# A change to a kernel

A Trainium2 kernel in raw Bass. Each change is traced through the code before it is run; then its result is given, and at the end why.

## The inputs

From the reference program:

~~~python
D_MODEL = 1024
BATCH = 1
SEQ = 128
DEPTH = 2
DEC_BATCH = 1
DEC_SEQ = 256
PAST_LEN = 128
GRID_W = 64
N_EVEN = (DEPTH + 1) // 2
N_ODD = DEPTH // 2
HEAD_DIM = 64
ML_HEADS = 4
ML_DK = 128
ML_DV = 128
ML_CHUNK = 64
WIN_Q_HEADS = 8
WIN_KV_HEADS = 2
WIN_GROUP = WIN_Q_HEADS // WIN_KV_HEADS
WIN = 128
WIN_BLOCK = 128
MLA_HEADS = 8
MLA_NOPE = 64
MLA_ROPE = 32
MLA_V = 64
MLA_Q_LORA = 256
MLA_KV_LORA = 128
NAT_HEADS = 8
NAT_ROWS = 8
NAT_COLS = 16
N_GROUPS = 4
EXPERTS_PER_GROUP = 8
N_EXPERTS = N_GROUPS * EXPERTS_PER_GROUP
TOP_K = 2
EXPERT_FF = 512
MOE_BLOCK = 128
Q_BLOCK = 128
ROPE_BASE = 10000.0
EPS = 1e-6
EVEN_SPLITS = (ML_HEADS * ML_DK, ML_HEADS * ML_DK, ML_HEADS * ML_DV, ML_HEADS * ML_DV, 4 * ML_HEADS,
               WIN_Q_HEADS * HEAD_DIM, WIN_KV_HEADS * HEAD_DIM, WIN_KV_HEADS * HEAD_DIM)
EVEN_IN = sum(EVEN_SPLITS)
EVEN_MIX = ML_HEADS * ML_DV + WIN_Q_HEADS * HEAD_DIM
ODD_IN = sum(ODD_SPLITS)
~~~

The reference program's inputs, by name, type and shape:

~~~text
x_prompt: float32 [1, 128, 1024]
x_sample: float32 [1, 256, 1024]
state_ml_c: float32 [1, 1, 2, 4, 128, 128]
state_ml_n: float32 [1, 1, 2, 4, 128]
state_ml_m: float32 [1, 1, 2, 4]
cache_win_k: float32 [1, 1, 128, 2, 64]
cache_win_v: float32 [1, 1, 128, 2, 64]
cache_mla_ckv: float32 [1, 1, 128, 128]
cache_mla_kpe: float32 [1, 1, 128, 32]
cache_nat_k: float32 [1, 1, 128, 8, 64]
cache_nat_v: float32 [1, 1, 128, 8, 64]
c: float32 [1, 1024]
c_ctx: float32 [1024]
ada_w: float32 [2, 1024, 6144]
ada_b: float32 [2, 6144]
norm1_g: float32 [2, 1024]
norm2_g: float32 [2, 1024]
even_w_in: float32 [1, 1024, 2832]
ml_gate_b: float32 [1, 16]
ml_out_g: float32 [1, 128]
win_q_g: float32 [1, 64]
win_k_g: float32 [1, 64]
win_sink: float32 [1, 8]
even_w_out: float32 [1, 1024, 1024]
odd_w_in: float32 [1, 1024, 1952]
mla_q_a_g: float32 [1, 256]
mla_kv_a_g: float32 [1, 128]
mla_w_q_up: float32 [1, 256, 768]
mla_w_kv_up: float32 [1, 128, 1024]
mla_q_g: float32 [1, 96]
mla_k_g: float32 [1, 96]
nat_q_g: float32 [1, 64]
nat_k_g: float32 [1, 64]
nat_rpb: float32 [1, 8, 15, 31]
odd_w_out: float32 [1, 1024, 1024]
moe_w_group: float32 [2, 1024, 4]
moe_b_group: float32 [2, 4]
moe_w_expert: float32 [2, 1024, 32]
moe_b_expert: float32 [2, 32]
moe_w_gate: float32 [2, 32, 1024, 512]
moe_w_up: float32 [2, 32, 1024, 512]
moe_w_down: float32 [2, 32, 512, 1024]
~~~

## The kernel

This version passes the check below. Parts that the changes do not touch are left out, as marked.

~~~python
from contextlib import ExitStack, contextmanager
import numpy as np
import concourse.bass as bass
from concourse import mybir
F32 = mybir.dt.float32
I32 = mybir.dt.int32
U32 = mybir.dt.uint32
ALU = mybir.AluOpType
ACT = mybir.ActivationFunctionType
AX = mybir.AxisListType.X
P = 128
D = 1024
KC = D // P
NT = 3
SEQ, LAT = 128, 256
TOK = SEQ + LAT
GRID_W = 64
EPS = 1e-6
BIG = 1e30
N_EXP, N_GRP, PER_GRP, FF = 32, 4, 8, 512
HEADS, HD = 8, 64
ML_H, ML_D = 4, 128
MLA_QK, MLA_NOPE, MLA_ROPE = 96, 64, 32
RING = 6
# ... lines 25 to 45 left out
        at, w = CONST[name]
# ... lines 47 to 85 left out
        self.sem = ctx.enter_context(nc.semaphore(name))
        self.base = self.made = 0
    def adds(self, n):
        self.made += n
        return n
    def at(self, n):
        return self.base + n
    def now(self):
        return self.base + self.made
# ... lines 95 to 110 left out
class Trunk:
    def __init__(self, nc, ctx, I, O):
        self.nc, self.ctx, self.I, self.O = nc, ctx, I, O
        self.counters = {}
        sb = self.sb
# ... lines 116 to 119 left out
        self.ps = ctx.enter_context(nc.psum_tensor("ps", [P, 8, 512], F32))
# ... lines 121 to 124 left out
        self.mod_dram = dram("mod_rows", (2, 2, 6 * D))
        self.raw_dram = dram("raw_mod_rows", (2, 6 * D))
        self.h_dram = dram("h_rows", (TOK, D))
        self.y_dram = dram("expert_rows", (2 * TOK, D))
    def sb(self, ctx, name, shape, dt=F32):
        return ctx.enter_context(self.nc.sbuf_tensor(name, shape, dt))
    def counter(self, name):
        if name not in self.counters:
            self.counters[name] = Counter(self.nc, self.ctx, name)
        return self.counters[name]
    def c(self, name, parts=P):
        at, w = CONST[name]
        return self.const[0:parts, at:at + w]
    @contextmanager
    def loop(self, engine, start, end):
        before = {name: s.made for name, s in self.counters.items()}
# ... lines 141 to 151 left out
    def load_unit(self, sp, u, i=0):
        slot = u % RING
        if u >= RING:
            sp.wait_ge(self.unit_used.sem, u - RING + 1 + i * RING)
        if self.units[u][0] == "experts":
# ... lines 157 to 159 left out
            src = self.expert_source(l, e + 2 * i, part)
            dst = self.ring[:, slot, :].rearrange("p (c n) -> p c n", c=KC if part < 2 else FF // P)
        else:
            src, _ = self.units[u]
            dst = self.unit(u)
        sp.dma_start(dst, src).then_inc(self.landed[slot].sem, 16)
    def expert_source(self, l, e, part):
        w = self.I[("moe_w_gate", "moe_w_up", "moe_w_down")[part]][l]
        one = w[bass.ds(e, 1)]
# ... lines 169 to 171 left out
    def load_ahead(self, sp, first, end):
        if first == 0:
            for u in range(min(RING, len(self.units))):
                self.load_unit(sp, u)
        for u in range(first + RING, min(end + RING, len(self.units))):
            self.load_unit(sp, u)
    def used_at(self, u, i=0):
        return u + 1 + i * RING
    def landing(self, u):
        return self.landed[u % RING].sem
    def landed_at(self, u, i=0):
        return (u // RING + 1 + i) * 16
def spread(ap, parts=P):
    return ap.partition_broadcast(parts)
class Modulated:
    def __init__(self, T, columns):
        self.T, self.columns = T, columns
    def scalars(self, c, t):
        g = min(t, 1)
        return self.columns[:, 1, g, c:c + 1], self.columns[:, 0, g, c:c + 1]
    def scalar(self, out, src, c, t):
        scale, shift = self.scalars(c, t)
        return self.T.nc.scalar.activation(out, src, ACT.Identity, bias=shift, scale=scale)
    def vector(self, out, src, c, t):
        scale, shift = self.scalars(c, t)
        return self.T.nc.vector.tensor_scalar(out, src, scale, shift, ALU.mult, ALU.add)
    def copy_out(self, engine, turns, hT, modulate, parity, first=0, end=None):
        for g in range(first, len(turns.groups) if end is None else end):
            if g % 2 == parity:
                t, half = divmod(g, 2)
                engine.wait_ge(turns.done.sem, turns.done.at(g + 1))
                for k in range(4):
                    c = 4 * half + k
                    ins = modulate(hT[:, c, t * P:(t + 1) * P], turns.bank(g)[:, k * P:(k + 1) * P], c, t)
                ins.then_inc(turns.copied[parity].sem, turns.copied[parity].adds(1))
class Turns:
    BANKS = 2
    def __init__(self, T, groups):
        self.T, self.groups = T, groups
        self.done = T.counter("turned")
# ... lines 212 to 214 left out
    def tensor(self, pe, first=0, end=None):
        T = self.T
        for g in range(first, len(self.groups) if end is None else end):
# ... lines 218 to 223 left out
            for k, s in enumerate(sources):
                rows, cols = s.shape[0], int(np.prod(s.shape[1:]))
                ins = T.nc.tensor.transpose(self.bank(g)[0:cols, k * rows:(k + 1) * rows], s,
                                            T.c("ident")[0:rows, 0:rows])
            ins.then_inc(self.done.sem, self.done.adds(1))
# ... lines 229 to 235 left out
    def copy_out(self, engine, copy, parity, first=0, end=None):
        for g in range(first, len(self.groups) if end is None else end):
            if g % 2 == parity:
                sources, out, _ = self.groups[g]
                rows, cols = sources[0].shape[0], int(np.prod(sources[0].shape[1:]))
                engine.wait_ge(self.done.sem, self.done.at(g + 1))
                src = self.bank(g)[0:cols, 0:rows * len(sources)]
                if len(out.shape) == 3:
                    src = src.rearrange("p (k r) -> p k r", k=len(sources))
                copy(out, src).then_inc(self.copied[parity].sem, self.copied[parity].adds(1))
MOD_UNITS = 6 * D // 512
WIN_MOD = 5
class Modulation:
    BUFFERS = 4
    def __init__(self, T, ctx, first, start, end, banks):
        self.T, self.first, self.start, self.end, self.banks = T, first, start, end, banks
        self.rows = T.sb(ctx, f"mod{start}_rows", [2, self.BUFFERS, 512])
        self.copied = T.counter("mod_copied")
        self.stored = [T.counter(f"mod_stored{i}") for i in range(self.BUFFERS)]
    def tensor(self, pe, n, chunks=range(KC)):
        T, u = self.T, self.first + n
# ... lines 257 to 267 left out
    def scalar(self, act, n):
        T, k = self.T, n - self.start
        stored, row = self.stored[k % self.BUFFERS], self.rows[:, k % self.BUFFERS, :]
# ... lines 271 to 273 left out
        act.copy(row, T.ps[0:2, self.banks[k], :]).then_inc(self.copied.sem, self.copied.adds(1))
# ... lines 275 to 277 left out
        for stored in self.stored:
            act.wait_ge(stored.sem, stored.now())
class FinishModulation:
    HALF = 3 * D
    def __init__(self, T, ctx):
        self.T = T
        self.rows, self.bias, self.gain = (T.sb(ctx, "finish_" + n, [2, w])
                                           for n, w in (("rows", self.HALF), ("bias", self.HALF), ("gain", D)))
        self.loaded, self.done, self.stored = (T.counter("finish_" + n) for n in ("loaded", "done", "stored"))
    def load(self, pool, half):
        T, I = self.T, self.T.I
        cols = slice(half * self.HALF, (half + 1) * self.HALF)
        if half:
            pool.wait_ge(self.stored.sem, self.stored.at(16))
        for dst, src in ((self.rows, T.raw_dram[:, cols]), (self.bias, spread(I["ada_b"][1, cols], 2)),
                         (self.gain, spread(I[("norm1_g", "norm2_g")[half]][1], 2))):
            pool.dma_start(dst[:, :], src).then_inc(self.loaded.sem, self.loaded.adds(16))
    def finish(self, pool, half):
        T, nc = self.T, self.T.nc
        rows, bias, gain = self.rows[:, :], self.bias[:, :], self.gain[:, :]
        pool.wait_ge(self.loaded.sem, self.loaded.at(48 * (half + 1)))
        nc.gpsimd.tensor_tensor(rows, rows, bias, ALU.add).then_inc(self.done.sem, self.done.adds(1))
        pool.wait_ge(self.done.sem, self.done.now())
        scale = rows[:, D:2 * D]
        nc.gpsimd.tensor_scalar(scale, scale, 1.0, None, ALU.add).then_inc(self.done.sem, self.done.adds(1))
        pool.wait_ge(self.done.sem, self.done.now())
        nc.gpsimd.tensor_tensor(scale, scale, gain, ALU.mult).then_inc(self.done.sem, self.done.adds(1))
        pool.wait_ge(self.done.sem, self.done.now())
        pool.dma_start(T.mod_dram[1, :, half * self.HALF:(half + 1) * self.HALF], rows).then_inc(
            self.stored.sem, self.stored.adds(16))
def stage_modulation(T, first):
    nc, I = T.nc, T.I
    with ExitStack() as ctx:
        ce = T.sb(ctx, "ce", [P, 2, KC])
        rows = T.sb(ctx, "even_rows", [2, 6 * D])
        bias = T.sb(ctx, "even_bias", [2, 6 * D])
        gain = T.sb(ctx, "even_gain", [2, 2, D])
        loads, exp, silu = T.counter("loads_act"), T.counter("act_done"), T.counter("dve_done")
        bias_in, row_done, stored = T.counter("bias_in"), T.counter("row_done"), T.counter("stored_act")
        const_in = T.counter("const_in")
        block = ctx.enter_context(nc.Block())
        @block.sync
# ... lines 320 to 327 stand in the diff
            act.dma_start(T.cond[:, 1, :], I["c"][0].rearrange("(p c) -> p c", c=KC)).then_inc(loads.sem, loads.adds(16))
            act.dma_start(bias[:, :], spread(I["ada_b"][0], 2)).then_inc(bias_in.sem, bias_in.adds(16))
            for k, name in enumerate(("norm1_g", "norm2_g")):
                act.dma_start(gain[:, k, :], spread(I[name][0], 2)).then_inc(bias_in.sem, bias_in.adds(16))
            act.wait_ge(loads.sem, loads.at(32))
            act.activation(ce[:, :, :], T.cond[:, :, :], ACT.Exp, scale=-1.0).then_inc(exp.sem, exp.adds(1))
            act.wait_ge(T.unit_used.sem, T.used_at(first))
            act.dma_start(T.const[:, :], I["const"]).then_inc(const_in.sem, const_in.adds(16))
            act.dma_start(T.x[:, 0, :], I["x_prompt"][0]).then_inc(const_in.sem, const_in.adds(16))
            act.dma_start(T.x[:, 1:3, :], I["x_sample"][0].rearrange("(t p) d -> p t d", p=P)).then_inc(
                const_in.sem, const_in.adds(16))
            act.wait_ge(row_done.sem, row_done.at(MOD_UNITS + 2))
            act.dma_start(T.mod_dram[0], rows[:, :]).then_inc(stored.sem, stored.adds(16))
# ... lines 341 to 343 left out
        def _(dve):
# ... lines 345 to 352 left out
            for n in range(MOD_UNITS):
                dve.wait_ge(T.unit_used.sem, T.used_at(first + n))
                cols = slice(n * 512, n * 512 + 512)
                nc.vector.tensor_tensor(rows[:, cols], T.ps[0:2, n % 2, :], bias[:, cols], ALU.add).then_inc(
                    row_done.sem, row_done.adds(1))
            dve.wait_ge(row_done.sem, row_done.at(MOD_UNITS))
            for k, at in ((0, D), (1, 4 * D)):
                r = rows[:, at:at + D]
# ... lines 361 to 363 left out
        def _(pe):
            pe.wait_ge(silu.sem, silu.at(3))
            for n in range(MOD_UNITS):
# ... lines 367 to 375 left out
def stage_projection(T, l, first, z):
# ... lines 377 to 379 left out
    with ExitStack() as ctx:
        columns = T.sb(ctx, f"columns{l}", [P, 2, 2, KC])
        h = T.sb(ctx, f"h{l}", [P, 2, D])
        hT = T.sb(ctx, f"hT{l}", [P, KC, TOK])
        stat = T.sb(ctx, f"stat{l}", [P, 2, NT])
        loads, squares, rstd, row = T.counter("loads_act"), T.counter("squares"), T.counter("rstd"), T.counter("rows")
        product, out = T.counter("product"), (T.counter("z_act"), T.counter("z_dve"))
        groups = []
        for t in range(NT):
            for k in range(2):
                src = [h[:, t % 2, c::KC] for c in range(4 * k, 4 * k + 4)]
                ready = (row, t + 1) if k == 0 else None
                groups.append((src, hT[:, 4 * k:4 * k + 4, t * P:(t + 1) * P], ready))
        turns = Turns(T, groups)
        modulated = Modulated(T, columns)
        block = ctx.enter_context(nc.Block())
        def z_out(engine, copy, parity):
            for e in range(n_units * NT):
                if e % 2 != parity:
                    continue
                n, t = divmod(e, NT)
                cols = min(512, total - n * 512)
                if t < NT - 1:
                    engine.wait_ge(product.sem, product.at(n * (NT - 1) + t + 1))
                else:
                    engine.wait_ge(T.unit_used.sem, T.used_at(first + n))
# ... lines 406 to 411 stand in the diff
            for g in range(2):
                act.dma_start(columns[:, :, g, :],
                              T.mod_dram[l, g, 0:2 * D].rearrange("(k p c) -> p k c", k=2, c=KC)).then_inc(
                                  loads.sem, loads.adds(16))
            for t in range(NT):
                if t >= 1:
                    act.wait_ge(squares.sem, squares.at(t))
                act.activation(hT[:, 0:KC, 0:P], T.x[:, t, :].rearrange("p (c n) -> p c n", c=KC),
                                          ACT.Square, accum_out=stat[:, 0, t:t + 1]).then_inc(squares.sem, squares.adds(1))
            act.wait_ge(squares.sem, squares.at(NT))
            act.wait_ge(loads.sem, loads.at(32))
            modulated.copy_out(act, turns, hT, modulated.scalar, 0)
# ... lines 424 to 443 stand in the diff
            z_out(dve, nc.vector.tensor_copy, 1)
        @block.tensor
        def _(pe):
            turns.tensor(pe)
            turns.wait_all(pe)
            for n in range(n_units):
                cols = min(512, total - n * 512)
                pe.wait_ge(T.landing(first + n), T.landed_at(first + n))
                for t in range(NT):
# ... lines 453 to 455 left out
                    for c in range(KC):
                        ins = nc.tensor.matmul(T.ps[:, 4 + e % 4, 0:cols], hT[:, c, t * P:(t + 1) * P],
# ... lines 458 to 463 left out
def stage_output(T, l, first, mix):
    nc = T.nc
    with ExitStack() as ctx:
        mixT = T.sb(ctx, f"mixT{l}", [P, KC, TOK])
        part = T.sb(ctx, f"part{l}", [P, 2, 512])
        gate = T.sb(ctx, f"gate{l}", [P, 2, D])
        loads = T.counter("loads_act")
        product, used, steps = T.counter("product"), T.counter("row_done"), T.counter("dve_done")
        groups = [([mix[:, t, c::KC] for c in range(4 * k, 4 * k + 4)],
                   mixT[:, 4 * k:4 * k + 4, t * P:(t + 1) * P], None) for t in range(NT) for k in range(2)]
        turns = Turns(T, groups)
        block = ctx.enter_context(nc.Block())
        @block.sync
        def _(sp):
            T.load_ahead(sp, first, first + 2)
        @block.scalar
        def _(act):
            act.dma_start(gate[:, :, :], spread(T.mod_dram[l, :, 2 * D:3 * D])).then_inc(loads.sem, loads.adds(16))
            turns.copy_out(act, nc.scalar.copy, 0)
        @block.vector
        def _(dve):
            turns.copy_out(dve, nc.vector.tensor_copy, 1)
            dve.wait_ge(loads.sem, loads.at(16))
            for e in range(2 * NT):
# ... lines 488 to 492 left out
                cols = slice(n * 512, n * 512 + 512)
# ... lines 494 to 517 left out
class Attention:
    def __init__(self, T, ctx, name, groups):
        self.T, self.groups = T, groups
# ... lines 521 to 526 left out
        self.shift = T.sb(ctx, name + "_shift", [P, n])
# ... lines 528 to 530 left out
        names = ("score", "shift", "prob", "turn", "out", "sink_in", "sink_out", "group")
# ... lines 532 to 535 left out
        T, nc, n = self.T, self.T.nc, len(self.units)
# ... lines 537 to 568 left out
    def copy_out(self, engine, copy, u):
        if 0 <= u < len(self.units):
            keys = self.units[u][1].shape[1]
            engine.wait_ge(self.s_turn.sem, self.s_turn.at(u + 1))
            if u >= 2:
                engine.wait_ge(self.s_out.sem, self.s_out.at(u - 1))
            copy(self.probT[:, u % 2, 0:keys], self.T.ps[:, 2 + u % 2, 0:keys]).then_inc(self.copied[u % 2].sem, self.copied[u % 2].adds(1))
    def sinks(self):
        return [g for g in range(len(self.groups)) if self.groups[g][2] is not None]
    def scalar(self, act):
        nc, n = self.T.nc, len(self.units)
        for i in range(n + 3):
            if i < n:
                q, k, _, mask, scale = self.units[i]
# ... lines 583 to 586 left out
                src = self.T.ps[:, i % 2, 0:keys] if mask is None else self.masked[:, i % 2, 0:keys]
                act.activation(self.prob[:, i % 2, 0:keys], src, ACT.Exp, bias=self.shift[:, i:i + 1],
                                              scale=scale, accum_out=self.sum[:, i:i + 1]).then_inc(self.s_prob.sem, self.s_prob.adds(1))
# ... lines 590 to 596 left out
    def vector(self, dve):
        nc, T, n = self.T.nc, self.T, len(self.units)
        steps = T.counter("dve_done")
        for i in range(n + 3):
            if i < n:
                g, h = self.place(i)
                q, k, _, mask, scale = self.units[i]
# ... lines 604 to 618 left out
                if sink is None:
                    nc.vector.tensor_scalar(self.shift[:, i:i + 1], top, -scale, None, ALU.mult).then_inc(self.s_shift.sem, self.s_shift.adds(1))
# ... lines 621 to 645 left out
def stage_window(T, first, z, mix):
    nc, I, O = T.nc, T.I, T.O
    qk_heads = 10
    with ExitStack() as ctx:
        sq = mix[:, :, 0:qk_heads * HD]
        rot = z[:, 1:3, WQ0:WQ0 + qk_heads * HD]
        stat = T.sb(ctx, "win_stat", [P, 2, NT * qk_heads])
# ... lines 653 to 658 left out
        loads, squares, sums, rstd = T.counter("loads_act"), T.counter("squares"), T.counter("sums"), T.counter("rstd")
        steps, ready, rotated, stored = (T.counter("dve_done"), T.counter("rows"), T.counter("pool_done"),
                                         T.counter("stored_act"))
# ... lines 662 to 671 left out
        turns = Turns(T, groups)
        att_groups = []
        for t in range(NT):
            units = []
            for h in range(HEADS):
                kv = h // 4
                rows = slice(kv * HD, kv * HD + HD)
# ... lines 679 to 693 left out
        def _(act):
            for dst, src in ((gains[:, 0, :], spread(I["win_q_g"][0])), (gains[:, 1, :], spread(I["win_k_g"][0])),
# ... lines 696 to 698 left out
                act.dma_start(dst, src).then_inc(loads.sem, loads.adds(16))
            act.activation(sq[:, :, :], qk, ACT.Square).then_inc(squares.sem, squares.adds(1))
# ... lines 701 to 711 left out
        def _(pool):
            pool.wait_ge(sums.sem, sums.at(1))
            nc.gpsimd.tensor_scalar(stat[:, 0, :], stat[:, 0, :], 1.0 / HD, EPS, ALU.mult, ALU.add).then_inc(rstd.sem, rstd.adds(1))
            pool.wait_ge(rstd.sem, rstd.now())
            nc.gpsimd.tensor_tensor(stat[:, 1, :], stat[:, 0, :], T.c("half")[:, 0:NT * qk_heads], ALU.pow).then_inc(rstd.sem, rstd.adds(1))
# ... lines 717 to 722 left out
        def _(dve):
            dve.wait_ge(squares.sem, squares.at(1))
            nc.vector.reduce_sum(stat[:, 0, :].rearrange("p (t h) -> p t h", t=NT),
                                         sq[:, :, :].rearrange("p t (h d) -> p t h d", d=HD), AX).then_inc(sums.sem, sums.adds(1))
            dve.wait_ge(loads.sem, loads.at(5 * 16))
            nc.vector.tensor_scalar(sink[:, HEADS:], sink[:, 0:HEADS], -1.0, None, ALU.mult).then_inc(steps.sem, steps.adds(1))
            dve.wait_ge(steps.sem, steps.now())
            dve.wait_ge(rstd.sem, rstd.at(2))
# ... lines 731 to 756 left out
def rope(T, dve, x, swapped, straight, straight_ready, heads, width, done):
    nc, steps = T.nc, T.counter("dve_done")
    q = width // 4
    for t in range(2):
        src = x[:, t].rearrange("p h (a b d) -> p h a b d", a=2, b=2)
        dst = swapped[:, t, 0:heads * width].rearrange("p (h a b d) -> p h a b d", h=heads, a=2, b=2)
# ... lines 763 to 771 left out
    ins.then_inc(done.sem, done.adds(1))
def stage_mlstm(T, first, z, mix):
    nc, I, O = T.nc, T.I, T.O
# ... lines 775 to 777 left out
    with ExitStack() as ctx:
        sb = lambda name, shape: T.sb(ctx, "ml_" + name, shape)
# ... lines 780 to 796 left out
        stat = sb("stat", [P, 2, NT * ML_H])
        gain = sb("gain", [P, ML_D])
        squares_at = z[:, :, 0:512]
        loads, steps, act_steps, pool_steps = (T.counter("loads_act"), T.counter("dve_done"), T.counter("act_done"),
                                               T.counter("pool_done"))
        gates_turned, gates_in, logs, rows = (T.counter("ml_" + n) for n in ("gates_turned", "gates_in", "logs", "rows"))
# ... lines 803 to 806 left out
        stored, v_in, squares, sums, rstd = (T.counter("stored_act"), T.counter("ml_v"), T.counter("squares"),
# ... lines 808 to 813 left out
        turns = Turns(T, groups)
# ... lines 815 to 891 left out
            nc.gpsimd.tensor_tensor(stat[:, 1, :], stat[:, 0, :], T.c("half")[:, 0:NT * ML_H], ALU.pow).then_inc(rstd.sem, rstd.adds(1))
        @block.vector
        def _(dve):
# ... lines 895 to 959 left out
            for i in range(len(pairs) + 2):
                if i < len(pairs):
# ... lines 962 to 969 left out
                    for slot, (s, t) in enumerate(tiles[0:3] + [tiles[3 + d]]):
# ... lines 971 to 976 left out
                        done = log_d if slot == 3 else steps
# ... lines 978 to 1085 left out
def stage_mla_heads(T, z, mix, qT, kT, v):
    nc, I, O = T.nc, T.I, T.O
    QW, KVW = HEADS * MLA_QK, HEADS * 2 * HD
    with ExitStack() as ctx:
        sb = lambda name, shape: T.sb(ctx, "mla_" + name, shape)
        k = sb("k", [P, 4, QW])
        stat = sb("stat", [P, 2, 6])
# ... lines 1093 to 1105 left out
        loads, steps, pool_steps = T.counter("loads_act"), T.counter("dve_done"), T.counter("pool_done")
        squares, sums, rstd, normed = T.counter("squares"), T.counter("sums"), T.counter("rstd"), T.counter("normed")
        straight, ready, product = T.counter("straight"), T.counter("rows"), T.counter("product")
        out = (T.counter("z_act"), T.counter("z_dve"))
        stored = T.counter("stored_act")
# ... lines 1111 to 1120 left out
        turns = Turns(T, groups)
# ... lines 1122 to 1124 left out
        def products_out(engine, copy, parity):
            for e, (what, t, half) in enumerate(jobs):
# ... lines 1127 to 1130 left out
                if what == "q":
                    copy(q[:, t, half * 384:(half + 1) * 384], bank[:, 0:384]).then_inc(out[parity].sem, out[parity].adds(1))
                else:
                    both = bank.rearrange("p (h n) -> p h n", h=4)
                    heads = slice(4 * half, 4 * half + 4)
                    copy(k_heads[:, t, heads, 0:HD], both[:, :, 0:HD]).then_inc(T.counter("aside").sem, 1)
# ... lines 1137 to 1140 left out
        def _(act):
            for dst, src in ((g_qa, spread(I["mla_q_a_g"][0])), (g_kv, spread(I["mla_kv_a_g"][0])),
# ... lines 1143 to 1147 left out
                act.dma_start(dst, src).then_inc(loads.sem, loads.adds(16))
            act.activation(q_room[:, 0:NT * 384].rearrange("p (t n) -> p t n", t=NT), low, ACT.Square).then_inc(squares.sem, squares.adds(1))
# ... lines 1150 to 1154 left out
            act.activation(q_room[:, 0:NT * QW].rearrange("p (t n) -> p t n", t=NT), q, ACT.Square).then_inc(squares.sem, squares.adds(1))
# ... lines 1156 to 1158 left out
            act.activation(k_room[:, 0:4 * QW].rearrange("p (t n) -> p t n", t=4), k[:, :, :], ACT.Square).then_inc(squares.sem, squares.adds(1))
# ... lines 1160 to 1168 left out
        def power(pool, s, ready_at, scales):
            pool.wait_ge(sums.sem, sums.at(ready_at))
            for cols, n in scales:
                nc.gpsimd.tensor_scalar(s[:, 0, cols], s[:, 0, cols], 1.0 / n, EPS, ALU.mult, ALU.add).then_inc(rstd.sem, rstd.adds(1))
                pool.wait_ge(rstd.sem, rstd.now())
            width = s.shape[2]
            nc.gpsimd.tensor_tensor(s[:, 1, :], s[:, 0, :], T.c("half")[:, 0:width], ALU.pow).then_inc(rstd.sem, rstd.adds(1))
        @block.gpsimd
        def _(pool):
            power(pool, stat, 2, ((slice(0, 3), 256), (slice(3, 6), P)))
            pool.wait_ge(loads.sem, loads.at(9 * 16))
# ... lines 1180 to 1188 left out
        def _(dve):
            dve.wait_ge(squares.sem, squares.at(1))
            sq = q_room[:, 0:NT * 384].rearrange("p (t n) -> p t n", t=NT)
            nc.vector.reduce_sum(stat[:, 0, 0:3], sq[:, :, 0:256], AX).then_inc(sums.sem, sums.adds(1))
            nc.vector.reduce_sum(stat[:, 0, 3:6], sq[:, :, 256:384], AX).then_inc(sums.sem, sums.adds(1))
            dve.wait_ge(loads.sem, loads.at(9 * 16))
            dve.wait_ge(rstd.sem, rstd.at(3))
# ... lines 1196 to 1201 left out
            nc.vector.tensor_copy(stat[:, 0, 0:1], stat[:, 1, 0:1]).then_inc(normed.sem, normed.adds(1))
            turns.copy_out(dve, nc.vector.tensor_copy, 1, 0, 3)
            products_out(dve, nc.vector.tensor_copy, 1)
            for n, (x, tiles, s, room, g, last) in enumerate((
                    (q_heads, NT, stat_q, q_room, 0, 3), (k_heads, 4, stat_k, k_room, 1, 5))):
                dve.wait_ge(squares.sem, squares.at(2 + n))
                nc.vector.reduce_sum(s[:, 0, :].rearrange("p (t h) -> p t h", t=tiles),
                                             room[:, 0:tiles * QW].rearrange("p (t h d) -> p t h d", t=tiles, h=HEADS), AX).then_inc(sums.sem, sums.adds(1))
                dve.wait_ge(rstd.sem, rstd.at(5 + 2 * n))
# ... lines 1211 to 1264 left out
def stage_neighbourhood(T, z, mix):
    nc, I, O = T.nc, T.I, T.O
    ROWS, RPB_COLS = LAT // GRID_W, 31
    with ExitStack() as ctx:
        sb = lambda name, shape: T.sb(ctx, "nat_" + name, shape)
# ... lines 1270 to 1273 left out
        stat = sb("stat", [P, 2, 2, NT * HEADS])
        loads, tables, steps = T.counter("loads_act"), T.counter("loads_pool"), T.counter("dve_done")
        squares, sums, rstd, ready = T.counter("squares"), T.counter("sums"), T.counter("rstd"), T.counter("rows")
        zeroed, stored = T.counter("pool_done"), T.counter("stored_act")
# ... lines 1278 to 1283 left out
        for j in range(4):
            at = slice(NK0 + j * P, NK0 + (j + 1) * P)
            groups.append(([z[:, 0, at], kc[:, j * P:(j + 1) * P], z[:, 1, at], z[:, 2, at]], kT[:, j, :],
                           (loads, 4 * 16) if j == 0 else None))
        turns = Turns(T, groups)
        att_groups = []
        for t in range(NT):
            units = []
            for h in range(HEADS):
                rows = slice((h % 2) * HD, (h % 2) * HD + HD)
                k = key_order(kT[rows, h // 2, :])[min(t, 1)]
# ... lines 1295 to 1297 left out
                units.append((qT[rows, h // 2, t * P:(t + 1) * P], k, values, mask, HD ** -0.5))
# ... lines 1299 to 1302 left out
        def _(act):
            for dst, src in ((gains[:, 0, :], spread(I["nat_q_g"][0])), (gains[:, 1, :], spread(I["nat_k_g"][0])),
                             (kc[:, :], I["cache_nat_k"][0, 0].rearrange("s h d -> s (h d)")),
                             (vc[:, :], I["cache_nat_v"][0, 0].rearrange("s h d -> s (h d)"))):
                act.dma_start(dst, src).then_inc(loads.sem, loads.adds(16))
            for n in range(2):
                act.activation(room[n], parts[n], ACT.Square).then_inc(squares.sem, squares.adds(1))
            turns.copy_out(act, nc.scalar.copy, 0)
# ... lines 1311 to 1315 left out
        def _(sp):
            rpb = I["nat_rpb"]
            for h in range(HEADS):
                for r in range(ROWS):
                    first = (h * 15 + 7 - r) * RPB_COLS + 15 - (GRID_W - 1)
                    src = bass.AP(tensor=rpb.tensor, offset=rpb.offset + first,
                                  ap=[[1, GRID_W], [RPB_COLS, ROWS], [1, GRID_W]])
                    part = slice((r % 2) * GRID_W, (r % 2 + 1) * GRID_W)
                    dst = bias[part, r // 2, h, P:].rearrange("p (k c) -> p k c", k=ROWS)
                    sp.dma_start(dst, src).then_inc(tables.sem, tables.adds(16))
        @block.gpsimd
        def _(pool):
            nc.gpsimd.memset(bias[:, :, :, 0:P], 0.0).then_inc(zeroed.sem, zeroed.adds(1))
            pool.wait_ge(sums.sem, sums.at(2))
            flat = stat[:, :, :, :].rearrange("p a b n -> p a (b n)")
            nc.gpsimd.tensor_scalar(flat[:, 0, :], flat[:, 0, :], 1.0 / HD, EPS, ALU.mult, ALU.add).then_inc(rstd.sem, rstd.adds(1))
            pool.wait_ge(rstd.sem, rstd.now())
            nc.gpsimd.tensor_tensor(flat[:, 1, :], flat[:, 0, :], T.c("half")[:, 0:2 * NT * HEADS], ALU.pow).then_inc(rstd.sem, rstd.adds(1))
        @block.vector
        def _(dve):
            for n in range(2):
                dve.wait_ge(squares.sem, squares.at(n + 1))
                nc.vector.reduce_sum(stat[:, 0, n, :].rearrange("p (t h) -> p t h", t=NT), heads(room[n]), AX).then_inc(sums.sem, sums.adds(1))
            dve.wait_ge(rstd.sem, rstd.at(2))
            dve.wait_ge(loads.sem, loads.at(4 * 16))
            for n in range(2):
                x = heads(parts[n])
                each = stat[:, 1, n, :].rearrange("p (t h) -> p t h", t=NT).unsqueeze(3).broadcast_to([P, NT, HEADS, HD])
# ... lines 1344 to 1356 left out
            turns.copy_out(dve, nc.vector.tensor_copy, 1)
# ... lines 1358 to 1371 left out
def stage_router(T, l, plan):
    nc, I = T.nc, T.I
    R = N_GRP + N_EXP
    with ExitStack() as ctx:
        sb = lambda name, shape: T.sb(ctx, f"r{l}_" + name, shape)
        scale, shift = sb("scale", [P, 2, D]), sb("shift", [P, 2, D])
        h, hT = sb("h", [P, NT, D]), sb("hT", [P, KC, TOK])
        w, bias = sb("w", [P, KC, R]), sb("bias", [P, R])
        stat = sb("stat", [P, 2, NT])
        logit = sb("logit", [P, NT, R])
        top, least = sb("top", [P, 3, NT]), sb("least", [P, 3, NT])
        cand, chosen_g = sb("cand", [P, NT, N_EXP]), sb("chosen_g", [P, NT, N_GRP])
        g_exp, p_top, ratio = sb("g_exp", [P, NT, N_GRP]), sb("p_top", [P, NT]), sb("ratio", [P, 2, NT])
        left = sb("left", [P, NT, N_EXP])
        chosen, both = sb("chosen", [P, 2, NT, N_EXP]), sb("both", [P, NT, N_EXP])
        rank = sb("rank", [P, NT + 1, N_EXP])
        above = sb("above", [P, N_EXP * (MAX_BLK - 1)])
        extra, upto, start = sb("extra", [P, N_EXP]), sb("upto", [P, N_EXP]), sb("start", [P, N_EXP])
        picked = sb("picked", [P, NT, N_EXP])
        r, base, q, row, blk, tmp = (sb(n, [P, 2 * NT]) for n in ("rk", "base", "q", "row", "blk", "tmp"))
        row_hot, blk_hot = sb("row_hot", [P, 2 * NT, BLK]), sb("blk_hot", [P, 2 * NT, N_BLK])
# ... lines 1393 to 1398 stand in the diff
        shifted, exps, marked = T.counter("r_shifted"), T.counter("r_exps"), T.counter("r_marked")
# ... lines 1400 to 1453 stand in the diff
            dve.wait_ge(steps.sem, steps.now())
            def first_largest(x, n, k, out):
                c = cand[:, :, 0:n]
                v.reduce_max(top[:, k, :], x, AX).then_inc(steps.sem, steps.adds(1))
                dve.wait_ge(steps.sem, steps.now())
                v.tensor_tensor(c, x, wide(top[:, k, :], n), ALU.is_equal).then_inc(steps.sem, steps.adds(1))
                dve.wait_ge(steps.sem, steps.now())
                v.scalar_tensor_tensor(out=c, in0=c, scalar=-64.0,
                                          in1=T.c("iota")[:, 0:n].unsqueeze(1).broadcast_to([P, NT, n]),
# ... lines 1463 to 1511 left out
            for k in range(2):
                part = slice(k * NT, (k + 1) * NT)
# ... lines 1514 to 1570 left out
        def _(pe):
            turns.tensor(pe)
            turns.wait_all(pe)
            pe.wait_ge(loads.sem, loads.at(6 * 16))
            for t in range(NT):
                for c in range(KC):
                    ins = nc.tensor.matmul(T.ps[:, 4, t * R:(t + 1) * R], hT[:, c, t * P:(t + 1) * P], w[:, c, :],
# ... lines 1578 to 1595 left out
def stage_experts(T, l, first, plan):
# ... lines 1597 to 1600 left out
    with ExitStack() as ctx:
        sb = lambda name, shape: T.sb(ctx, tag + name, shape)
# ... lines 1603 to 1611 left out
        stored = [T.counter(f"y_stored{i}") for i in range(2)]
        turned, turned_out, sigmoid = T.counter("x_turned"), T.counter("x_turned_out"), T.counter("sigmoid")
# ... lines 1614 to 1655 left out
        def _(sp):
# ... lines 1657 to 1660 left out
            def extra(i):
                e = sp.value_load(plan.over[0:1, bass.ds(i, 1)], min_val=0, max_val=N_EXP - 1)
                sp.wait_ge(o["turn"].sem, i + 1)
# ... lines 1664 to 1666 left out
                sp.wait_ge(o["gate"].sem, i + 1)
# ... lines 1668 to 1671 left out
        def _(pool):
            for b in range(N_EXP + 3):
# ... lines 1674 to 1679 left out
                if b >= 3:
                    done = b - 3
                    pool.wait_ge(y_act.sem, y_act.at(done + 1))
                    pool.wait_ge(y_dve.sem, y_dve.at(done + 1))
                    nc.gpsimd.indirect_dma_start(
                        out=T.y_dram, out_offset=plan.targets(done), in_=y[:, done % 2, :], in_offset=None,
                        bounds_check=2 * TOK - 1, oob_is_err=False).then_inc(stored[done % 2].sem, stored[done % 2].adds(16))
# ... lines 1687 to 1708 left out
                    oob_is_err=False).then_inc(o["stored"].sem, 16)
# ... lines 1710 to 1739 left out
                turn(pe, over_x, T.ps[:, 0, :]).then_inc(o["turned"].sem, 1)
# ... lines 1741 to 1749 left out
        def _(act):
            def copy_turned(i, s):
                act.wait_ge(turned.sem, turned.at(count(i, s, 1)))
                nc.scalar.copy(xT[:, s, :], T.ps[:, 0, :]).then_inc(turned_out.sem, turned_out.adds(1))
            def step(i, s):
# ... lines 1755 to 1759 left out
                nc.scalar.activation(sig[:, :], gate_ps, ACT.Exp, scale=-1.0).then_inc(sigmoid.sem, sigmoid.adds(1))
# ... lines 1761 to 1764 left out
                nc.scalar.copy(y[:, s, 0:512], T.ps[0:BLK, 3, :]).then_inc(y_act.sem, y_act.adds(1))
# ... lines 1766 to 1770 left out
            def extra(i):
                act.wait_ge(o["turned"].sem, i + 1)
                nc.scalar.copy(xT[:, 0, :], T.ps[:, 0, :]).then_inc(o["xT"].sem, 1)
                act.wait_ge(o["gate"].sem, i + 1)
                nc.scalar.activation(sig[:, :], gate_ps, ACT.Exp, scale=-1.0).then_inc(o["sig"].sem, 1)
                act.wait_ge(o["down"].sem, i + 1)
                for n in range(2):
                    nc.scalar.copy(y[:, 0, n * 512:(n + 1) * 512], T.ps[0:BLK, 3 + n, :]).then_inc(o["y"].sem, 1)
                act.wait_ge(o["stored"].sem, i * 16 + 16)
# ... lines 1780 to 1782 left out
        def _(dve):
            v = nc.vector
            def step(i, s):
# ... lines 1786 to 1799 left out
                v.tensor_copy(y[:, s, 512:D], T.ps[0:BLK, 4, :]).then_inc(y_dve.sem, y_dve.adds(1))
# ... lines 1801 to 1814 left out
def stage_combine(T, l, plan):
    nc, O = T.nc, T.O
    with ExitStack() as ctx:
        gate = T.sb(ctx, f"gate2_{l}", [P, 2, D])
        rows = T.sb(ctx, f"rows{l}", [P, 2 * NT, D])
        loads, steps, added = T.counter("loads_act"), T.counter("dve_done"), T.counter("rows")
        fetched = [T.counter(f"fetched{t}") for t in range(NT)]
        stored = T.counter("stored_act")
# ... lines 1823 to 1865 left out
        T = Trunk(nc, ctx, I, O)
        first = 0
# ... lines 1868 to 1915 left out
    I = {name: nc.dram_tensor("in_" + name, a.shape, mybir.dt.from_np(a.dtype), kind="ExternalInput").ap()
         for name, a in arrays.items()}
# ... lines 1918 to 1921 left out
~~~

## The check

Each version is built for the chip and then run in the instruction-level simulator with its race detector on. The run must end, and the outputs must be finite and agree with the reference within bounds. A version can fail by a data race, a semaphore race, a deadlock, NaN or inf, wrong values, a read of memory that it has not written, or a refusal by the build. The simulator fills memory that was never written with NaN and refuses most reads of bytes that still belong to an earlier tile.

## Change 1, to the kernel above

~~~diff
--- before.py
+++ after.py
@@ -320,8 +320,6 @@
         def _(sp):
             sp.wait_ge(loads.sem, loads.at(32))
             T.load_ahead(sp, first, first + MOD_UNITS - RING + 2)
-            sp.wait_ge(stored.sem, stored.at(16))
-            T.load_ahead(sp, first + MOD_UNITS - RING + 2, first + MOD_UNITS)
         @block.scalar
         def _(act):
             act.dma_start(T.cond[:, 0, :], I["c_ctx"].rearrange("(p c) -> p c", c=KC)).then_inc(loads.sem, loads.adds(16))
@@ -406,6 +404,9 @@
                 copy(z[:, t, n * 512:n * 512 + cols], T.ps[:, 4 + e % 4, 0:cols]).then_inc(out[parity].sem, out[parity].adds(1))
         @block.sync
         def _(sp):
+            if l == 0:
+                sp.wait_ge(loads.sem, loads.at(32))
+                T.load_ahead(sp, first + 2 - RING, first)
             T.load_ahead(sp, first, first + n_units)
         @block.scalar
         def _(act):
@@ -424,20 +425,25 @@
             z_out(act, nc.scalar.copy, 0)
         @block.gpsimd
         def _(pool):
-            pool.wait_ge(squares.sem, squares.at(NT))
-            nc.gpsimd.tensor_scalar(stat[:, 0, :], stat[:, 0, :], 1.0 / D, EPS, ALU.mult, ALU.add).then_inc(rstd.sem, rstd.adds(1))
-            pool.wait_ge(rstd.sem, rstd.now())
-            nc.gpsimd.tensor_tensor(stat[:, 1, :], stat[:, 0, :], T.c("half")[:, 0:NT], ALU.pow).then_inc(rstd.sem, rstd.adds(1))
+            for t in range(NT):
+                one = slice(t, t + 1)
+                pool.wait_ge(squares.sem, squares.at(t + 1))
+                nc.gpsimd.tensor_scalar(stat[:, 0, one], stat[:, 0, one], 1.0 / D, EPS, ALU.mult, ALU.add).then_inc(
+                    rstd.sem, rstd.adds(1))
+                pool.wait_ge(rstd.sem, rstd.now())
+                nc.gpsimd.tensor_tensor(stat[:, 1, one], stat[:, 0, one], T.c("half")[:, 0:1], ALU.pow).then_inc(
+                    rstd.sem, rstd.adds(1))
         @block.vector
         def _(dve):
-            dve.wait_ge(rstd.sem, rstd.at(2))
             for t in range(NT):
+                dve.wait_ge(rstd.sem, rstd.at(2 * t + 2))
                 if t >= 2:
                     dve.wait_ge(turns.done.sem, turns.done.at(2 * (t - 1)))
                 nc.vector.tensor_scalar(h[:, t % 2, :], T.x[:, t, :], stat[:, 1, t:t + 1], None, ALU.mult).then_inc(
                     row.sem, row.adds(1))
                 if t == 0:
                     dve.wait_ge(loads.sem, loads.at(32))
+                    dve.wait_ge(squares.sem, squares.at(NT))
                 else:
                     modulated.copy_out(dve, turns, hT, modulated.vector, 1, 2 * (t - 1), 2 * t)
             modulated.copy_out(dve, turns, hT, modulated.vector, 1, 2 * NT - 2)
@@ -1393,6 +1399,8 @@
         marks = sb("marks", [P, 2 * NT, 2, N_BLK])
         table = sb("table", [BLK, 2 * N_BLK])
         before, over = sb("before", [1, OVER, N_EXP]), sb("over", [1, OVER + 1])
+        columns = sb("columns", [P, 2, 2, KC])
+        rows_in = T.counter("rows_in")
         loads, squares, rstd, rows = T.counter("loads_act"), T.counter("squares"), T.counter("rstd"), T.counter("rows")
         steps, stored, product = T.counter("dve_done"), T.counter("stored_act"), T.counter("product")
         blank = T.counter("blank")
@@ -1400,54 +1408,71 @@
         groups = [([h[:, t, c::KC] for c in range(4 * k, 4 * k + 4)], hT[:, 4 * k:4 * k + 4, t * P:(t + 1) * P],
                    (rows, t + 1) if k == 0 else None) for t in range(NT) for k in range(2)]
         turns = Turns(T, groups)
+        modulated = Modulated(T, columns)
+        modulated_rows = T.counter("modulated_rows")
         block = ctx.enter_context(nc.Block())
         @block.scalar
         def _(act):
             with nc.allow_non_contiguous_dma(reason="the router's narrow weights"):
-                for dst, src in ((scale[:, :, :], spread(T.mod_dram[l, :, 4 * D:5 * D])),
-                                 (shift[:, :, :], spread(T.mod_dram[l, :, 3 * D:4 * D])),
+                by_feature = T.mod_dram[l, :, 3 * D:5 * D].rearrange("g (k p c) -> g p k c", k=2, c=KC)
+                for dst, src in ((columns[:, :, 0, :], by_feature[0]), (columns[:, :, 1, :], by_feature[1]),
                                  (w[:, :, 0:N_GRP], I["moe_w_group"][l].rearrange("(p c) n -> p c n", c=KC)),
                                  (w[:, :, N_GRP:], I["moe_w_expert"][l].rearrange("(p c) n -> p c n", c=KC)),
                                  (bias[:, 0:N_GRP], spread(I["moe_b_group"][l])),
                                  (bias[:, N_GRP:], spread(I["moe_b_expert"][l]))):
                     act.dma_start(dst, src).then_inc(loads.sem, loads.adds(16))
+                for dst, src in ((scale[:, :, :], spread(T.mod_dram[l, :, 4 * D:5 * D])),
+                                 (shift[:, :, :], spread(T.mod_dram[l, :, 3 * D:4 * D]))):
+                    act.dma_start(dst, src).then_inc(rows_in.sem, rows_in.adds(16))
             for t in range(NT):
                 if t >= 1:
                     act.wait_ge(squares.sem, squares.at(t))
                 act.activation(hT[:, 0:KC, 0:P], T.x[:, t, :].rearrange("p (c n) -> p c n", c=KC),
                                           ACT.Square, accum_out=stat[:, 0, t:t + 1]).then_inc(squares.sem, squares.adds(1))
             act.wait_ge(squares.sem, squares.at(NT))
-            turns.copy_out(act, nc.scalar.copy, 0)
-            act.wait_ge(rows.sem, rows.at(NT))
-            act.dma_start(T.h_dram.rearrange("(t p) d -> p t d", p=P), h[:, :, :]).then_inc(stored.sem, stored.adds(16))
+            act.wait_ge(loads.sem, loads.at(6 * 16))
+            modulated.copy_out(act, turns, hT, modulated.scalar, 0)
             act.wait_ge(shifted.sem, shifted.at(1))
             act.activation(g_exp[:, :, :], g_exp[:, :, :], ACT.Exp).then_inc(exps.sem, exps.adds(1))
             act.wait_ge(shifted.sem, shifted.at(2))
             act.activation(ratio[:, 0, :], ratio[:, 0, :], ACT.Exp).then_inc(exps.sem, exps.adds(1))
+            act.wait_ge(modulated_rows.sem, modulated_rows.at(2 * NT))
+            act.dma_start(T.h_dram.rearrange("(t p) d -> p t d", p=P), h[:, :, :]).then_inc(stored.sem, stored.adds(16))
             act.wait_ge(stored.sem, stored.at(16))
         @block.gpsimd
         def _(pool):
             nc.gpsimd.memset(plan.x_in[:, :, :], 0.0).then_inc(blank.sem, blank.adds(1))
-            pool.wait_ge(squares.sem, squares.at(NT))
-            nc.gpsimd.tensor_scalar(stat[:, 0, :], stat[:, 0, :], 1.0 / D, EPS, ALU.mult, ALU.add).then_inc(rstd.sem, rstd.adds(1))
-            pool.wait_ge(rstd.sem, rstd.now())
-            nc.gpsimd.tensor_tensor(stat[:, 1, :], stat[:, 0, :], T.c("half")[:, 0:NT], ALU.pow).then_inc(rstd.sem, rstd.adds(1))
+            for t in range(NT):
+                one = slice(t, t + 1)
+                pool.wait_ge(squares.sem, squares.at(t + 1))
+                nc.gpsimd.tensor_scalar(stat[:, 0, one], stat[:, 0, one], 1.0 / D, EPS, ALU.mult, ALU.add).then_inc(
+                    rstd.sem, rstd.adds(1))
+                pool.wait_ge(rstd.sem, rstd.now())
+                nc.gpsimd.tensor_tensor(stat[:, 1, one], stat[:, 0, one], T.c("half")[:, 0:1], ALU.pow).then_inc(
+                    rstd.sem, rstd.adds(1))
+            pool.wait_ge(rows_in.sem, rows_in.at(32))
+            for t in range(NT):
+                g = min(t, 1)
+                pool.wait_ge(turns.done.sem, turns.done.at(2 * t + 2))
+                nc.gpsimd.tensor_tensor(h[:, t, :], h[:, t, :], scale[:, g, :], ALU.mult).then_inc(
+                    modulated_rows.sem, modulated_rows.adds(1))
+                pool.wait_ge(modulated_rows.sem, modulated_rows.now())
+                nc.gpsimd.tensor_tensor(h[:, t, :], h[:, t, :], shift[:, g, :], ALU.add).then_inc(
+                    modulated_rows.sem, modulated_rows.adds(1))
         @block.vector
         def _(dve):
             v = nc.vector
             def wide(a, n):
                 return a.unsqueeze(len(a.shape)).broadcast_to(list(a.shape) + [n])
-            dve.wait_ge(loads.sem, loads.at(6 * 16))
-            dve.wait_ge(rstd.sem, rstd.at(2))
             for t in range(NT):
-                g = min(t, 1)
-                v.scalar_tensor_tensor(out=h[:, t, :], in0=T.x[:, t, :], scalar=stat[:, 1, t:t + 1],
-                                          in1=scale[:, g, :], op0=ALU.mult, op1=ALU.mult).then_inc(steps.sem, steps.adds(1))
-                dve.wait_ge(steps.sem, steps.now())
-                v.tensor_tensor(h[:, t, :], h[:, t, :], shift[:, g, :], ALU.add).then_inc(rows.sem, rows.adds(1))
-                if t >= 1:
-                    turns.copy_out(dve, v.tensor_copy, 1, 2 * (t - 1), 2 * t)
-            turns.copy_out(dve, v.tensor_copy, 1, 2 * NT - 2)
+                dve.wait_ge(rstd.sem, rstd.at(2 * t + 2))
+                v.tensor_scalar(h[:, t, :], T.x[:, t, :], stat[:, 1, t:t + 1], None, ALU.mult).then_inc(rows.sem, rows.adds(1))
+                if t == 0:
+                    dve.wait_ge(loads.sem, loads.at(6 * 16))
+                    dve.wait_ge(squares.sem, squares.at(NT))
+                else:
+                    modulated.copy_out(dve, turns, hT, modulated.vector, 1, 2 * (t - 1), 2 * t)
+            modulated.copy_out(dve, turns, hT, modulated.vector, 1, 2 * NT - 2)
             dve.wait_ge(product.sem, product.at(1))
             v.tensor_tensor(logit[:, :, :], T.ps[:, 4, 0:NT * R].rearrange("p (t n) -> p t n", t=NT),
                                bias[:, :].unsqueeze(1).broadcast_to([P, NT, R]), ALU.add).then_inc(steps.sem, steps.adds(1))
~~~

### Trace

1. Hunks in order.
 - Modulation sync: drops the `stored.at(16)` wait and the second `load_ahead`.
 - Projection sync: for `l == 0`, waits `loads.at(32)` and calls `load_ahead(first + 2 - RING, first)`.
 - Projection pool and vector: rstd is formed per tile. `rstd` now counts 6, DVE waits `2 * t + 2`, and a `squares.at(NT)` wait is added.
 - Router declarations: `columns` [128,2,2,8], counters `rows_in` and `modulated_rows`, and a `Modulated`.
 - Router scalar: `columns` DMAs count on `loads`; scale and shift rows count on `rows_in`. Copies go through `modulated.scalar`, and the `h_dram` store moves later.
 - Router pool: per-tile rstd, then in-place modulation of `h`.
 - Router vector: `tensor_scalar` into `h`, with modulated copies.

2. Are the same units loaded? `MOD_UNITS` = 6·1024/512 = 12, `RING` = 6. With modulation's first at 0, the remaining call `load_ahead(0, 8)` loads units 0–5 and then `range(6, 14)`. The dropped call was `load_ahead(8, 12)`, so units 14–17. With the projection's first at 12, the new call is `load_ahead(8, 12)`, again `range(14, 18)`, and the next call starts at 18. No gap or repeat. The stage firsts are set in unprinted lines; consecutive stages give 0 and 12.

3. Can the moved loads hang or overwrite a live slot? Unit 14 waits `unit_used` ≥ 9 and unit 17 waits ≥ 12. Modulation uses twelve units, so all are met on entry to the projection. Each load waits for the earlier user of its slot. The wait `loads.at(32)` is met by the two `columns` DMAs that ACT issues first, and neither depends on SP.

4. The removed wait on `stored`: does `mod_dram[0]` still land before the projection reads it? SP's wait was one guard. The end of modulation's scalar block is in lines 341 to 343, left out, so whether ACT waits there cannot be shown. The router, which also has a `stored` DMA on ACT, ends with `act.wait_ge(stored.sem, stored.at(16))`. The removed SP wait stood before prefetches and delayed them. This stays a residual risk, not a finding. The Trainium skill's DMA page says that same-queue issue does not order DMAs, so a wait would be required.

5. Projection pool, run by hand. t=0: waits squares 1, scales `stat[:, 0, 0:1]` (rstd 1), waits 1, pow (rstd 2). t=1: squares 2, rstd 3, wait 3, rstd 4. t=2 ends at 6. ACT may be writing `stat[:, 0, 1:2]` while the pool works on column 0; these are different 4-byte columns. The in-place scale of column t follows the square of that tile. `T.c("half")[:, 0:1]` is a prefix of the constant used before at width `NT`; operand and output are both [128,1] in SBUF, legal for GpSimd.

6. Could DVE's wait for 2 be met by the scale of tile 1 instead of pow of tile 0? Both increments come from the Pool queue, which is strict FIFO in the Trainium skill's PSUM page. Completion needs all eight cores, and each core takes instructions in order, so tile 1's instruction cannot complete before tile 0's pow. Wait 2t+2 therefore means pow(t).

7. Projection vector. ACT's squares dump into `hT[:, 0:KC, 0:P]`, which is also the destination of groups 0 and 1. DVE formerly inherited the finish of all squares through rstd 2; now rstd 2 covers only tile 0. DVE's first copy is group 1, at t=1, after the new `dve.wait_ge(squares.sem, squares.at(NT))` at t=0. ACT's group 0 follows its own wait for NT. At t=2, `h[:, 0]` is rewritten after `turns.done.at(2)`, when groups 0 and 1 have been read. The dump closes on the added wait.

8. Is there a cycle among these? DVE t=0 raises `row` 1 before waiting for squares. ACT's squares wait on nothing from DVE or PE. PE's group 2 needs `row` 2, raised before DVE copies group 1. ACT frees group 0's bank. Progress is possible at every step.

9. Router columns. `3 * D:5 * D` split as `(k p c)` gives k=0 shift at 3D and k=1 scale at 4D. `scalars` takes `[:, 1, g, c]` as scale and `[:, 0, g, c]` as shift, which matches. Feature = p·8+c agrees with `h[:, t, c::KC]` and with the `w` layout. Stored scale already includes 1 + and the gain: stage_modulation's pairs `(1, 4 * D)` and, for l=1, `rows[:, D:2 * D]` of half 1 give 4D. Each `by_feature[g]` is [128,2,8], equal to `columns[:, :, g, :]`.

10. Router counts. Six DMAs still make `loads` 96: two `columns`, two `w`, two `bias`. PE's printed `loads.at(6 * 16)` still covers `w`. DVE waits 96 before its copies and before reading `bias`; ACT waits 96 before its copies. Scale and shift make `rows_in` 32, and the pool waits 32 before reading either. Every new buffer has its writer ahead of its reader.

11. In-place modulation of `h` against PE's transposes. The pool waits `turns.done.at(2 * t + 2)`: 2, 4, 6. Groups 2t and 2t+1 are the only readers of tile t, and PE finishes in program order. PE had waited `rows` t+1, so DVE's write of the tile also precedes. Multiply raises `modulated_rows` to 1, a wait for 1 follows, then add raises 2; then 3, 4 and 5, 6. The wait between covers the same-engine dependence.

12. The store. ACT waits `modulated_rows.at(2 * NT)` = 6 before the `h_dram` DMA and `stored.at(16)` after it. Could its place behind the exponentials deadlock? Those need `shifted`, which DVE raises after the logits; the logits need PE and copies, not the store. The pool needs only `squares`, `rows_in` and `turns.done`, besides its own `rstd` and `modulated_rows`. No printed consumer sits between.

13. Router vector: t=0 writes `h[:, 0]` and raises `rows` 1, then waits for loads and squares. t=1 copies group 1, t=2 copies group 3, the tail copies group 5. ACT copies 0, 2, 4. The tile-0 dump in `hT` is closed as in step 7. Three `steps` increments vanish; the printed waits use `steps.now()`. Whether a hidden line uses an absolute `steps.at` cannot be seen.

14. Values. `hT` becomes (x·rstd)·scale + shift, and `h` after the pool the same: the former formula up to rounding. Growth is 128 bytes per partition and two semaphores, small.

15. No fault follows from the printed lines. The riskiest new access is the pool's overwrite of `h` in place, closed by `turns.done.at(2 * t + 2)`. The early DVE write over the square dump is closed by `squares.at(NT)`. What remains is the unseen end of modulation's scalar block and unseen router counts. The forecast is a pass.

Verdict before the run: it passes the check (chance of passing: 87 in 100).

### Result

The version passed the check.

## Why change 1 passed

A near version failed with a data race:

~~~text
RaceCondition: Single-core race (core 0)
WRITE(hT0) without proper synchronization with prior op WRITE(hT0) which is Activation instruction #15, but this WRITE is only synchronized with Activation instructions through #14.
Prior Instruction I-296 : ACT Activation wait:S[squares]>=2 out=[dt.float32@hT0_set:[[3072, 128], [384, 8], [1, 128]], dt.float32@stat0_set+2:[[6, 128], [1, 1]]] in=[dt.float32@x_set+2048:[[3072, 128], [1, 1024]], 0, 1, 0] func=ActivationFunctionType.Square  update:S[squares]++1
[cut]
~~~

From that version to this one:

~~~diff
--- before.py
+++ after.py
@@ -444,4 +444,5 @@
                 if t == 0:
                     dve.wait_ge(loads.sem, loads.at(32))
+                    dve.wait_ge(squares.sem, squares.at(NT))
                 else:
                     modulated.copy_out(dve, turns, hT, modulated.vector, 1, 2 * (t - 1), 2 * t)
@@ -1469,4 +1470,5 @@
                 if t == 0:
                     dve.wait_ge(loads.sem, loads.at(6 * 16))
+                    dve.wait_ge(squares.sem, squares.at(NT))
                 else:
                     modulated.copy_out(dve, turns, hT, modulated.vector, 1, 2 * (t - 1), 2 * t)
~~~

The easiest place to break is the scratch use of `hT`. ACT's three squares each dump into `hT[:, 0:KC, 0:P]`, and the first DVE copy, group 1, writes `hT[:, 4:8, 0:P]`. Before the change, DVE's `rstd.at(2)` stood behind the pool's `squares.at(NT)`, so all three dumps had ended. Now the pool works per tile. Before its group 1 copy DVE has waited `rstd` 4, which stands only for squares 1 and 2; the third may still be writing.

The added `dve.wait_ge(squares.sem, squares.at(NT))` at t=0 orders that dump before the copy. Without it the near version failed: the prior write is the ACT Square with `wait:S[squares]>=2`, its accumulator at `stat0_set+2` and its input at `x_set+2048`, so tile 2. The later write is synchronised only "through #14", while that square is #15. The part of the message shown does not print the later instruction; by the code it is DVE's copy of group 1, since ACT's own copies follow its wait for `NT`, DVE's later copies follow `rstd` 6, and the repair adds waits on DVE alone. The router has the same pattern and the same added wait; its race alone is not run.

The rule comes from the message and the code: two engines' writes to the same SBUF bytes need a wait covering the last earlier writer.

On a chip. No chip run of this version is shown, and a pass in the simulator leaves that open.

The trace in hindsight. The forecast was right, by the right cause. Step 7 decided it: it saw the dump share bytes with groups 0 and 1, saw that "now rstd 2 covers only tile 0", and closed on the added wait. It did not add that DVE holds `rstd` 4 by the copy, leaving only the third square open. Step 2's stage firsts, step 4's end of modulation's scalar block, step 9's 1 + and gain for layer 0, and step 13's possible absolute `steps.at` rested on left-out lines. The pass settles these doubts for the simulator's check, including the removed `stored` wait in step 4; it does not show which hidden line orders that store.

To carry over. When one wait for all tiles is split into per-tile waits, list the scratch bytes that the old wait also released, and check that the first later writer still waits for the last tile's scratch write.
